# A change to a kernel

A Trainium2 kernel in raw Bass. Each change is traced through the code before it is run; then its result is given, and at the end why.

## The inputs

From the reference program:

~~~python
D_MODEL = 1024
BATCH = 1
SEQ = 1024
DEPTH = 1
CHUNK = 64
HEAD_DIM = 64
A_Q_HEADS = 8
A_KV_HEADS = 2
A_GROUP = A_Q_HEADS // A_KV_HEADS
WINDOW = 128
WIN_CHUNKS = WINDOW // CHUNK
KEY_SPAN = WIN_CHUNKS * CHUNK
B_HEADS = 4
B_V_DIM = 2 * HEAD_DIM
Q_BLOCK = 128
D_FF = 4 * D_MODEL
PLE_DIM = 256
NUM_BUCKETS = 32
MAX_DISTANCE = 128
N_BIAS_HEADS = A_Q_HEADS + B_HEADS
A_Q_W = A_Q_HEADS * HEAD_DIM
A_KV_W = A_KV_HEADS * HEAD_DIM
B_QK_W = B_HEADS * 2 * HEAD_DIM
B_V_W = B_HEADS * B_V_DIM
IN_W = A_Q_W + 2 * A_KV_W + 2 * B_QK_W + B_V_W
MIX_W = A_Q_W + B_V_W
EPS = 1e-6
kernel_name = "hybrid_swa_sink_diffattn_block"
_drawn_inputs = setup_inputs
def setup_inputs(seed: int = 0) -> dict:
    key = jax.random.key(seed)
    ks = jax.random.split(key, 20)
    f32 = jnp.float32
    nrm = lambda k, shape, s: jax.random.normal(k, shape, f32) * s
    gain = lambda k, shape: 1.0 + 0.05 * jax.random.normal(k, shape, f32)
    return {
        "x": nrm(ks[0], (BATCH, SEQ, D_MODEL), 1.0),
        "p": nrm(ks[1], (DEPTH, BATCH, SEQ, PLE_DIM), 1.0),
        "attn_norm_g": gain(ks[2], (DEPTH, D_MODEL)),
        "w_in": nrm(ks[3], (DEPTH, D_MODEL, IN_W), D_MODEL ** -0.5),
        "rel_bias": nrm(ks[4], (NUM_BUCKETS, N_BIAS_HEADS), 0.5),
        "sinks": nrm(ks[5], (DEPTH, A_Q_HEADS), 1.0),
        "lam_q1": nrm(ks[6], (DEPTH, HEAD_DIM), 0.1),
        "lam_k1": nrm(ks[7], (DEPTH, HEAD_DIM), 0.1),
        "lam_q2": nrm(ks[8], (DEPTH, HEAD_DIM), 0.1),
        "lam_k2": nrm(ks[9], (DEPTH, HEAD_DIM), 0.1),
        "subln_g": gain(ks[10], (DEPTH, B_V_DIM)),
        "w_out": nrm(ks[11], (DEPTH, MIX_W, D_MODEL), MIX_W ** -0.5),
        "mlp_norm_g": gain(ks[12], (DEPTH, D_MODEL)),
        "w_up": nrm(ks[13], (DEPTH, D_MODEL, D_FF), D_MODEL ** -0.5),
        "w_down": nrm(ks[14], (DEPTH, D_FF, D_MODEL), D_FF ** -0.5),
        "ple_norm_g": gain(ks[15], (DEPTH, D_MODEL)),
        "w_ple_gate": nrm(ks[16], (DEPTH, D_MODEL, D_MODEL), D_MODEL ** -0.5),
        "w_ple_proj": nrm(ks[17], (DEPTH, PLE_DIM, D_MODEL), PLE_DIM ** -0.5),
        "final_norm_g": gain(ks[18], (D_MODEL,)),
    }
def setup_inputs(seed=0):
    import zlib
    import numpy as np
    out = dict(_drawn_inputs(seed))
    spreads = {}
    factors = {'sinks': 8.0, 'lam_q1': 104.816, 'lam_k2': 101.248, 'ple_norm_g': 23.09, 'lam_k1': 2.943}
    for name, (base, spread) in spreads.items():
        noise = np.random.default_rng([zlib.crc32(name.encode()), seed]).standard_normal(out[name].shape)
        drawn = base * np.exp(spread * noise) if base else spread * noise
        out[name] = __import__('jax').numpy.asarray(drawn.astype(out[name].dtype))
    for name, factor in factors.items():
        out[name] = (out[name] * factor).astype(out[name].dtype)
    return out
~~~

## The kernel

This version passes the check below. Parts that the changes do not touch are left out, as marked.

~~~python
from contextlib import ExitStack
import numpy as np
import concourse.bass as bass
from concourse import mybir
ALU = mybir.AluOpType
ACT = mybir.ActivationFunctionType
F32 = mybir.dt.float32
F32R = mybir.dt.float32r
AX_X = mybir.AxisListType.X
P = 128
T = 1024
D = 1024
DT = D // P
TT = T // P
HALF = T // 2
HD = 64
A_HEADS, B_HEADS = 8, 4
CHUNKS = 8
# ... lines 19 to 28 left out
VA_BLOCK = {0: 13, 1: 19}
OUT0 = 24
# ... lines 31 to 43 stand in the diff
def k_block(h):
    return 1 if h == 0 else 3 * h + 1
# ... lines 46 to 95 left out
def build(nc, x, p, attn_norm_g, w_in, rel_bias, sinks, lam_q1, lam_k1, lam_q2, lam_k2, subln_g, w_out,
          mlp_norm_g, w_up, w_down, ple_norm_g, w_gate, w_ple, final_norm_g, onehot, out):
    ctx = ExitStack()
    with ctx:
# ... lines 100 to 104 left out
        def at(name, shape, dtype, offset):
            return nc.alloc_sbuf_tensor_at(name, shape, dtype, offset=offset)
        def sem(name):
            return ctx.enter_context(nc.semaphore(name))
        KB_ = 1024
        a_u = area(64 * KB_)
        a_h = area(36 * KB_)
        a_z = area(68 * KB_)
# ... lines 113 to 119 left out
        z_lo = at("z_lo", [P, DT * T], F32R, a_u)
        block_lo = [at(f"block_lo{n}", [P, T], F32R, a_u + (32 + 4 * n) * KB_) for n in range(8)]
# ... lines 122 to 146 left out
        q_hi = [at(f"q_hi{hh}", [P, T], F32R, a_z + o * KB_) for hh, o in enumerate((64, 20, 12, 64))]
        z_hi = at("z_hi", [P, DT * T], F32R, a_z)
        up_hi = at("up_hi", [P, 7 * 2 * T], F32R, a_z)
        block_hi = [at(f"block_hi{n}", [P, T], F32R, a_z + (56 + 4 * n) * KB_) for n in range(3)]
        t4_lo = at("t4_lo", [P, 2 * T], F32R, a_z + 56 * KB_)
        first_a12 = at("first_a12", [P, D], F32, a_z + 64 * KB_)
# ... lines 153 to 158 stand in the diff
        y_out = at("y_out", [P, TT * D], F32, a_z)
        w_raw = at("w_raw", [P, 2 * D], F32, a_ring)
        raw_x = [at("raw_x0", [P, D], F32, a_acc), at("raw_x1", [P, D], F32, a_sq)]
        w_hi = at("w_hi", [P, 2 * D], F32R, a_ring + 8 * KB_)
        w_lo = at("w_lo", [P, 2 * D], F32R, a_ring + 16 * KB_)
        rstd = at("rstd", [P, T], F32, a_rstd)
        diag = at("diag", [P, TT * P], F32, a_rstd)
        acc_mlp = at("acc_mlp", [P, T], F32, a_rstd)
        acc = at("acc", [P, T], F32, a_acc)
# ... lines 168 to 170 left out
        sqt = at("sqt", [P, T], F32, a_sq)
# ... lines 172 to 175 left out
        g_col = small("g_col", 33)
# ... lines 177 to 193 left out
        def bank(b, n=1):
            return ps[:, 512 * b:512 * (b + n)]
# ... lines 196 to 202 stand in the diff
            return (ORDER[k] + 1) * P
        def s_at(k, t):
# ... lines 205 to 219 left out
        raw_full = [sem("raw_full0"), sem("raw_full1")]
        hi_done, lo_done = sem("hi_done"), sem("lo_done")
        blk_done = sem("blk_done")
        ps_free = sem("ps_free")
# ... lines 224 to 259 left out
        act_hi, act_ok = sem("act_hi"), sem("act_ok")
        sq_t, sq_ok = sem("sq_t"), sem("sq_ok")
        z_pos, z_sq = sem("z_pos"), sem("z_sq")
        t_ok, s_dve, s_pool = sem("t_ok"), sem("s_dve"), sem("s_pool")
        op_hi, op_lo = sem("op_hi"), sem("op_lo")
        p_done, dn_free = sem("p_done"), sem("dn_free")
# ... lines 266 to 275 left out
        ple_done, gt_r, gt_s, gt_m = sem("ple_done"), sem("gt_r"), sem("gt_s"), sem("gt_m")
        h_gain = sem("h_gain")
        y_tr, y_act, y_dve = sem("y_tr"), sem("y_act"), sem("y_dve")
        half_mm, h_last, sq_last = sem("half_mm"), sem("h_last"), sem("sq_last")
# ... lines 280 to 282 left out
        def half_of(r):
            return slice(r * HALF, (r + 1) * HALF)
# ... lines 285 to 308 left out
        def up_product(c, n):
            return stage_block(2 * c, n)
        def product(c, n):
            return stage_block(2 * c + 1, n)
# ... lines 313 to 326 left out
        def down_bank(c, n, i):
            a, b, third, d = pairs_of(c)
            pair = ((a, d), (third, b))[n % 2][i // 2]
            return bank(2 * pair + i % 2)
        RAW = {B11: 0, T3: 1, B22: 2, B21: 3, T1: 4, T2: 5, T4: 6}
        B12_RAW, B11_LO = 1, 7
# ... lines 333 to 339 stand in the diff
        wup_v, wdown_v, wple_v = kview(w_up), kview(w_down), kview(w_ple)
        wout_a = w_out.rearrange("(k p) n -> p k n", p=HD)
        @block.sync
        def _(sp):
            def raw(s):
                return w_raw[:, s * D:(s + 1) * D].rearrange("p (k m) -> p k m", m=P)
            def load(b, s, src, wait=True):
                if wait:
                    sp.wait_ge(lo_done, b - 1)
                for k in range(0, DT, 4):
                    sp.dma_start(raw(s)[:, k:k + 4, :], src[:, k:k + 4, :]).then_inc(raw_full[s], 16)
            def load_in(b, col, wait=True):
                load(b, b % 2, win_v[:, :, col:col + P], wait)
            def load_v(hh):
                load_in(v_block(hh), 1792 + hh * P, wait=hh > 0)
            def load_k(hh):
                load_in(k_block(hh), 1280 + hh * P, wait=hh > 0)
# ... lines 357 to 452 left out
            def load_lo(c, i):
                m = stream(c, i)
                sp.dma_start(up_lo[:, m % 2 * 2 * T:(m % 2 + 1) * 2 * T].bitcast(F32), lo_save[i]).then_inc(lo_in[m % 2], 16)
# ... lines 456 to 466 left out
            sp.wait_ge(lo_done, OUT1 + 7)
            load_a11(0)
            sp.wait_ge(lo_done, OUT1 + 8)
# ... lines 470 to 476 left out
            for c in range(CHUNKS):
                g = 2 * c
                if c:
                    sp.wait_ge(blk_done, up_product(c, 0) + 1 - DONE0)
# ... lines 481 to 488 stand in the diff
                    load_lo(c, 3)
                else:
                    sp.wait_ge(b22_lo, 4)
                    save_lo(3, up_lo[:, 2 * T:4 * T])
                sp.wait_ge(lo_done, up_product(c, 3) + 1)
                if c == 0:
                    sp.wait_ge(sq_ok, 2 * DT + 1)
                load_a22(g + 1)
                sp.wait_ge(lo_done, up_product(c, 4) + 1)
                load_a21(g + 1)
                sp.wait_ge(blk_done, up_product(c, 3) + 1 - DONE0)
                if c == 0:
                    sp.wait_ge(lo_saved[2], 16)
                    sp.wait_ge(lo_saved[4], 16)
# ... lines 503 to 508 stand in the diff
                        sp.wait_ge(lo_saved[n], 16)
                load_lo(c + 1, 0)
                sp.wait_ge(blk_done, up_product(c, 6) + 1 - DONE0)
                load_lo(c + 1, 1)
                sp.wait_ge(s_pool, 2 * g + 4)
                sp.wait_ge(s_dve, 2 * g + 4)
                load_a11(g + 2)
                sp.wait_ge(lo_done, product(c, 4) + 1)
                load_a21(g + 2)
                sp.wait_ge(lo_done, product(c, 5) + 1)
# ... lines 519 to 540 stand in the diff
            sp.wait_ge(blk_done, GATE0 - DONE0)
            sp.dma_start(p_raw[:, :].rearrange("q (t m) -> q t m", m=PLE),
# ... lines 543 to 550 left out
            for t in range(TT - 1):
# ... lines 552 to 555 left out
                sp.dma_start(out[0, t * P:(t + 1) * P, :], y_out[:, t * D:(t + 1) * D]).then_inc(y_out_sp, 16)
            sp.wait_ge(y_out_sp, 16 * (TT - 1))
        @block.gpsimd
        def _(pool):
# ... lines 560 to 662 left out
            slot = [w_raw[:, 0:D], w_raw[:, D:2 * D]]
            def raw_lo(b, raw):
                s = b % 2
                pool.wait_ge(hi_done, b + 1)
                nc.gpsimd.tensor_tensor(w_lo[:, s * D:(s + 1) * D], raw, w_hi[:, s * D:(s + 1) * D].bitcast(F32),
                                        ALU.subtract).then_inc(lo_done, 1)
            def sum_s2(g):
                pool.wait_ge(s_dve, 2 * g + 1)
                pool.wait_ge(lo_done, stage_block(g, 0) + 1)
                nc.gpsimd.tensor_tensor(slot[0], s_sum[:, :], slot[0], ALU.subtract).then_inc(s_pool, 1)
            def sum_s4(g):
                x = 1 - a22_slot(g)
                pool.wait_ge(raw_x_full[x], 32 * (g + 1))
                pool.wait_ge(lo_done, stage_block(g, 2) + 1)
                a12 = raw_x[x] if g else first_a12
                nc.gpsimd.tensor_tensor(s_sum[:, :], a12[:, :], slot[0], ALU.subtract).then_inc(s_pool, 1)
            add_square(DT - 1)
            for j in range(DT):
                if j < DT - 2:
                    split_lo(OUT1 + j + 2, j % 2)
                elif j == DT - 2:
                    raw_lo(MLP0, slot[0])
                if j == DT - 1:
# ... lines 686 to 700 stand in the diff
                if c:
                    raw_lo(up_product(c, 0), slot[0])
                    sum_s2(g)
                    raw_lo(up_product(c, 1), s_sum[:, :])
                raw_lo(up_product(c, 2), slot[0])
# ... lines 706 to 708 left out
                else:
                    raw_lo(up_product(c, 3), a12[:, :])
# ... lines 711 to 713 left out
                raw_lo(up_product(c, 4), slot[1])
# ... lines 715 to 721 stand in the diff
                sum_s2(g)
                raw_lo(product(c, 1), s_sum[:, :])
                raw_lo(product(c, 2), slot[0])
                sum_s4(g)
# ... lines 726 to 745 stand in the diff
                pool.wait_ge(pw_hi, j + 1)
                w = slice(2 * s * P, (2 * s + 2) * P)
                nc.gpsimd.tensor_tensor(ple_lo[:, 2 * T + 2 * s * P:2 * T + (2 * s + 2) * P], pw_raw[:, w],
                                        ple_hi[:, 2 * T + 2 * s * P:2 * T + (2 * s + 2) * P].bitcast(F32),
                                        ALU.subtract).then_inc(pw_lo, 1)
# ... lines 751 to 763 left out
        def _(act):
# ... lines 765 to 768 left out
            slot = [w_raw[:, 0:D], w_raw[:, D:2 * D]]
# ... lines 770 to 948 left out
            def slot_hi(b, s, n):
                act.wait_ge(raw_full[s], raw_count(n))
                raw_hi(b, slot[s])
# ... lines 952 to 963 left out
            for n, j in enumerate(OUT_ORDER):
# ... lines 965 to 973 left out
                if n % 2 == 0:
# ... lines 975 to 977 left out
                    nc.scalar.activation(b12_bank(j), h[:, j * T + HALF:(j + 1) * T], ACT.Copy,
                                         scale=g_col[:, 8 + j:9 + j]).then_inc(b12_ok, 1)
# ... lines 980 to 995 left out
            def round_block(dst, raw, ready, n):
                act.wait_ge(ready, n)
                nc.scalar.copy(dst[:, :], raw).then_inc(op_hi, 1)
            def square_hidden(c, m, raw, to):
                act.wait_ge(z_pos, 4 * c + m + 1)
                nc.scalar.activation(to, raw[:, :], ACT.Square).then_inc(z_sq, 1)
            def round_down(c, n, ready, count):
                if n >= 3:
                    act.wait_ge(blk_done, product(c, n - 3) + 1 - DONE0)
                _, _, third, d = pairs_of(c)
# ... lines 1006 to 1010 left out
            def copy_first(c):
                a, b, _, _ = pairs_of(c)
                act.wait_ge(blk_done, up_product(c, 0) + 1 - DONE0)
                if c:
                    act.wait_ge(dn_free, 32 * (c - 1) + 30)
                    nc.scalar.copy(bank(2 * b, 2), bank(2 * a, 2)).then_inc(up_copied, 1)
                else:
                    nc.scalar.copy(bank(2 * a, 2), bank(2 * b, 2)).then_inc(up_copied, 1)
            def copy_third(c):
# ... lines 1020 to 1025 stand in the diff
                last = c == CHUNKS - 1
                if c:
                    sum_hi(up_product(c, 1), s_sum[:, :], s_dve, 2 * g + 1)
                copy_first(c)
                if c:
                    sum_hi(up_product(c, 2), slot[0], s_pool, 2 * g + 1)
# ... lines 1032 to 1036 left out
                sum_hi(up_product(c, 5), s_sum[:, :], s_pool, 2 * g + 2)
                square_hidden(c, 0, r11, r11[:, :])
                if c == 0:
                    act.wait_ge(lo_saved[4], 16)
# ... lines 1041 to 1048 stand in the diff
                _, _, _, d = pairs_of(c)
                square_hidden(c, 2, r12, bank(2 * d, 2))
                round_down(c, 1, t_ok, 4 * c + 2)
                sum_hi(product(c, 1), s_sum[:, :], s_dve, 2 * g + 1)
                round_down(c, 2, t_ok, 4 * c + 3)
                square_hidden(c, 3, r21, r21[:, :])
                sum_hi(product(c, 2), slot[0], s_pool, 2 * g + 1)
                round_down(c, 3, z_sq, 4 * c + 2)
                sum_hi(product(c, 3), s_sum[:, :], s_pool, 2 * g + 2)
                round_down(c, 4, t_ok, 4 * c + 3)
                sum_hi(product(c, 4), slot[1], s_dve, 2 * g + 2)
# ... lines 1060 to 1092 stand in the diff
                act.wait_ge(pw_full[s], 8 * (j - s + 2))
                nc.scalar.copy(ple_hi[:, 2 * T + 2 * s * P:2 * T + (2 * s + 2) * P],
                               pw_raw[:, 2 * s * P:(2 * s + 2) * P]).then_inc(pw_hi, 1)
            for s in range(2):
                split_pw_hi(s, s, wait=False)
            act.wait_ge(ple_tr, 1)
            nc.scalar.copy(ple_hi[:, 0:T], bank(4, 2)).then_inc(ple_hi_ok, 1)
            take_rstd(3, 6)
            act.wait_ge(ple_tr, 2)
            nc.scalar.copy(ple_hi[:, T:2 * T], bank(6, 2)).then_inc(ple_hi_ok, 1)
            def sigmoid(n, s):
                act.wait_ge(gt_r, n + 1)
# ... lines 1105 to 1116 stand in the diff
                        final_gain(2 * i + s - 2)
            sigmoid(DT - 2, 0)
            for j in range(DT - 4, DT - 1):
                final_gain(j)
            for r in range(2):
                act.wait_ge(gt_r, DT + r)
                tj = temp[1][:, half_of(r)]
                nc.scalar.activation(tj, tj, ACT.Sigmoid).then_inc(gt_s, 1)
                act.wait_ge(h_last, r + 1)
                nc.scalar.activation(temp[0][:, half_of(r)],
                                     h[:, (DT - 1) * T + r * HALF:(DT - 1) * T + (r + 1) * HALF], ACT.Copy,
                                     scale=g_col[:, 24 + DT - 1:24 + DT]).then_inc(h_gain, 1)
            for t in Y_ACT:
                act.wait_ge(pow_ok, 4 + t // 4)
                act.wait_ge(y_tr, t + 1)
                nc.scalar.activation(y_out[:, t * D:(t + 1) * D], y_banks(t), ACT.Copy,
                                     scale=rs8[:, t:t + 1]).then_inc(y_act, 1)
# ... lines 1134 to 1137 left out
        def _(pe):
# ... lines 1139 to 1145 left out
            def wblock(b, pair, xh, xl, ready=None, base_=0, hooks=None):
                s = b % 2
                pe.wait_ge(lo_done, b + 1)
                for k in range(DT):
                    if hooks and k in hooks:
                        hooks[k]()
                    if ready is not None:
                        pe.wait_ge(ready, base_ + k + 1)
                    w0 = s * D + k * P
                    mm = passes(w_hi[:, w0:w0 + P], w_lo[:, w0:w0 + P], xh, xl, k, pair, k == 0, k == DT - 1)
                mm.then_inc(blk_done, 1)
            def half_step(bank_, s, half, k, xh, xl, first, last):
                w0 = s * D + k * P
                wh, wl = w_hi[:, w0:w0 + P], w_lo[:, w0:w0 + P]
                x0 = slice(k * T + half * HALF, k * T + (half + 1) * HALF)
                if xh is None:
                    xh, xl, x0 = u_hi[half], u_lo[half], slice(k * HALF, (k + 1) * HALF)
                for n, (w, xx) in enumerate(((wh, xh), (wh, xl), (wl, xh))):
                    mm = nc.tensor.matmul(bank(bank_), w, xx[:, x0], start=(first and n == 0), stop=(last and n == 2))
                return mm
            def half_block(s, half, ks, xh=None, xl=None, pair=None):
                pair = 2 * s if pair is None else pair
                for k in ks:
                    mm = half_step(pair + half, s, half, k, xh, xl, k == 0, k == DT - 1)
                return mm
# ... lines 1171 to 1237 left out
            def score_b(u):
# ... lines 1239 to 1245 left out
                for c in range(0, n, HALF):
                    w = min(HALF, n - c)
                    for m, (qq, kk) in enumerate(((qh, kh), (ql, kh), (qh, kl))):
                        for t in range(2):
                            rows, s0 = slice(t * HD, (t + 1) * HD), s_at(k, t) + c
# ... lines 1251 to 1281 left out
            def score_a(v):
# ... lines 1283 to 1297 left out
                for jj in range(2):
                    for g in range(2):
                        rows, c = slice(g * HD, (g + 1) * HD), s_a(v) + g * HALF + jj * 256
# ... lines 1301 to 1365 left out
            def part_a(q):
# ... lines 1367 to 1376 left out
                for n in o_share(q - 12):
                    j, step = o_step(n)
# ... lines 1379 to 1409 left out
            def sums(n, bank_, squares, missing=0):
                pe.wait_ge(sq_ok, (DT + 1) * n + DT - missing)
                for t in range(TT):
                    o = bank_ * 512 + t
                    mm = nc.tensor.matmul(ps[:, o:o + 1], squares[:, t * P:(t + 1) * P], ones[:, 0:1], start=True,
                                          stop=True)
                mm.then_inc(stat, 1)
            def step(o, w0, s, xh, xl, first, last, onto=False):
                wh, wl = w_hi[:, s * D + w0:s * D + w0 + P], w_lo[:, s * D + w0:s * D + w0 + P]
                for m, (w, xx) in enumerate(((wh, xh), (wh, xl), (wl, xh))):
                    mm = nc.tensor.matmul(o, w, xx, start=(first and m == 0), stop=(last and m == 2),
                                          skip_group_check=onto)
                return mm
# ... lines 1423 to 1460 left out
            def products(c, n):
                b = product(c, n)
                x = (B11, T1, T2, B22, T3, T4, B21)[n]
                xh, xl = block_hi[n % 3], block_lo[RAW[x] if n else B11_LO]
                pe.wait_ge(lo_done, b + 1)
                pe.wait_ge(op_lo, 7 * c + n + 1)
                for i in range(4):
                    if n < 2 and i in (0, 2):
                        if (n, i) == (0, 2):
                            pe.wait_ge(op_lo, 7 * c + 2)
                        elif (n, i) == (1, 0):
                            pe.wait_ge(t_ok, 4 * c + 4)
                        else:
                            pe.wait_ge(z_pos, 4 * c + (1, 4)[n])
                    elif n in (2, 3, 4, 5):
                        pe.wait_ge(dn_free, 32 * c + 4 * (n - 2) + i + 1)
                    elif n == 6:
                        pe.wait_ge(dn_free, 32 * c + 16 + 2 * i + 2)
                    for kk in range(2):
# ... lines 1480 to 1495 stand in the diff
                        pe.wait_ge(t_lo, 16)
                        sums(1, 5, acc_mlp)
                    if (c, n) == (0, 3):
                        up_products(c, n, range(1))
                        spread(2, 4)
# ... lines 1501 to 1531 stand in the diff
                mm.then_inc(ple_done, 1)
            def turn_ple(k):
# ... lines 1534 to 1537 left out
                mm.then_inc(ple_tr, 1)
            def turn_second():
# ... lines 1540 to 1550 stand in the diff
            pe.wait_ge(ple_lo_ok, 2)
            ple(0, 0, free=False)
            ple(1, 1, free=False)
            for j in range(2, DT - 2):
                gate_block(j)
                ple(j, j % 2)
# ... lines 1557 to 1563 stand in the diff
                    mm = nc.tensor.transpose(ps[:, o + j * P:o + (j + 1) * P], src, ident[:, :])
                return mm
# ... lines 1566 to 1576 stand in the diff
                    mm = nc.tensor.matmul(ps[:, 6 * 512 + TT + t:6 * 512 + TT + t + 1], sqt[:, t * P:(t + 1) * P],
                                          ones[:, 0:1], start=True, stop=True)
# ... lines 1579 to 1583 left out
            pe.wait_ge(gt_r, DT + 1)
# ... lines 1585 to 1595 left out
        def _(dve):
# ... lines 1597 to 1717 left out
            def lo_a(v):
                j0 = 2 * (v % 2)
                hi, lo = u_tokens(u_hi, v // 2, j0, j0 + 2), u_tokens(u_lo, v // 2, j0, j0 + 2)
# ... lines 1721 to 1723 left out
            def take_out(j, half):
                b = JOB_BANK[f"O{j}", half]
                hj = h[:, j * T + half * HALF:j * T + (half + 1) * HALF]
# ... lines 1727 to 1822 left out
            for hh in range(B_HEADS):
                for k in range(TT):
                    if (hh, k) == (3, 7):
                        dve.wait_ge(bias_ok, 3)
# ... lines 1827 to 1845 stand in the diff
                diagonals(n)
                dve.wait_ge(rstd_ok, n)
            def gained_rest(x, i, j, half, out_at, hi_ok, n, out_ok):
                o = up_hi_at(x) + i * HALF
                dve.wait_ge(hi_ok, n)
                nc.vector.scalar_tensor_tensor(out=up_lo[:, out_at:out_at + HALF],
                                               in0=h[:, j * T + half * HALF:j * T + (half + 1) * HALF],
                                               scalar=g_col[:, 8 + j:9 + j], in1=up_hi[:, o:o + HALF].bitcast(F32),
                                               op0=ALU.mult, op1=ALU.subtract).then_inc(out_ok, 1)
            def token_sum(i, n):
                x = T_ORDER[n]
                out = bank(T_BANK[x])
                g0, g4 = g_col[:, 8 + i:9 + i], g_col[:, 12 + i:13 + i]
# ... lines 1859 to 1883 left out
            def sum_s1(g):
                x = a22_slot(g)
                dve.wait_ge(raw_full[1], raw_count(g))
                dve.wait_ge(raw_x_full[x], 32 * (g + 1))
                if g:
                    dve.wait_ge(lo_done, stage_block(g - 1, 5 if g % 2 else 3) + 1)
                nc.vector.tensor_tensor(s_sum[:, :], w_raw[:, D:2 * D], raw_x[x][:, :], ALU.add).then_inc(s_dve, 1)
# ... lines 1891 to 1895 left out
            def first_s2():
                dve.wait_ge(s_dve, 1)
                dve.wait_ge(lo_done, MLP0 + 1)
                nc.vector.tensor_tensor(w_raw[:, 0:D], s_sum[:, :], w_raw[:, 0:D], ALU.subtract).then_inc(s_pool, 1)
# ... lines 1900 to 1903 left out
            for n, j in enumerate(OUT_ORDER):
# ... lines 1905 to 1913 left out
                else:
                    for m in range(1, 4):
# ... lines 1916 to 1927 stand in the diff
                for i in range(4):
                    gained_rest(B21, i, i + 4, 0, i * HALF, b21_hi, i + 1, b21_lo)
                dve.wait_ge(stat, 1)
                mean_square(2, ps[:, 5 * 512:5 * 512 + TT])
                dve.wait_ge(blk_done, up_product(0, 1) + 1 - DONE0)
# ... lines 1933 to 1935 left out
            def plus_third(c, to, n):
                a, b, third, d = pairs_of(c)
                dve.wait_ge(blk_done, up_product(c, n) + 1 - DONE0)
                dve.wait_ge(up_third, c + 1)
                if c:
                    dve.wait_ge(dn_free, 32 * c)
                nc.vector.tensor_tensor(bank(2 * to, 2), bank(2 * b, 2), block_raw[RAW[T4]][:, :], ALU.subtract
                                        ).then_inc(up_sum, 1)
            def hidden(c, m, pair, half, raw):
                z = bank(2 * pair, 2).rearrange("p (i t) -> p i t", t=HALF)
                to = raw[:, :].rearrange("p (i t) -> p i t", t=HALF)
                r = rstd[:, half_of(half)].unsqueeze(1).to_broadcast([P, 2, HALF])
                nc.vector.scalar_tensor_tensor(out=to, in0=z, scalar=0.0, in1=r, op0=ALU.max,
                                               op1=ALU.mult).then_inc(z_pos, 1)
            def rest(count, lo, raw, hi):
                dve.wait_ge(op_hi, count)
                nc.vector.tensor_tensor(block_lo[lo][:, :], raw, hi[:, :].bitcast(F32), ALU.subtract).then_inc(op_lo, 1)
            def rest_of(c, n):
                _, _, third, d = pairs_of(c)
# ... lines 1955 to 1959 left out
            def gather(c, n):
                d0 = 32 * c + 4 * n if n < 5 else 32 * c + 4 * n + 4
                for i in range(4):
# ... lines 1963 to 1982 left out
                    for hq in to:
                        nc.vector.tensor_tensor(hq, o, hq, ALU.add).then_inc(dn_free, 1)
            for c in range(CHUNKS):
                a, b, third, d = pairs_of(c)
                g = 2 * c
                last = c == CHUNKS - 1
# ... lines 1989 to 1992 left out
                    dve.wait_ge(rstd_ok, 2)
# ... lines 1994 to 2019 stand in the diff
                block_sum(third2, r22[:, :], d2)
                dve.wait_ge(t_ok, 4 * c + 2)
                block_sum(block_raw[RAW[T3]][:, :], third2, r11[:, :])
                rest_of(c, 1)
                dve.wait_ge(blk_done, up_product(c, 6) + 1 - DONE0)
                hidden(c, 3, b, 0, r21)
                rest_of(c, 2)
                dve.wait_ge(z_sq, 4 * c + 4)
# ... lines 2028 to 2035 left out
                rest_of(c, 5)
# ... lines 2037 to 2048 stand in the diff
                nc.vector.tensor_tensor(ple_lo[:, k * T:(k + 1) * T], bank(4 + 2 * k, 2),
                                        ple_hi[:, k * T:(k + 1) * T].bitcast(F32), ALU.subtract).then_inc(ple_lo_ok, 1)
            def gate(j, s):
# ... lines 2052 to 2058 stand in the diff
                dve.wait_ge(gt_m, j + 1)
                nc.vector.tensor_tensor(hj, hj, tj, ALU.add).then_inc(ps_free, 1)
            for j in range(DT - 2):
                gate(j, j % 2)
            gate(DT - 2, 0)
# ... lines 2064 to 2070 stand in the diff
                hj = h[:, (DT - 1) * T + r * HALF:(DT - 1) * T + (r + 1) * HALF]
                dve.wait_ge(gt_s, DT + r)
                dve.wait_ge(ple_done, DT)
# ... lines 2074 to 2080 stand in the diff
                c = slice(4 * r, 4 * r + 4)
                dve.wait_ge(stat, 4 + r)
                nc.vector.scalar_tensor_tensor(out=mean[:, c], in0=ps[:, 6 * 512 + TT + 4 * r:6 * 512 + TT + 4 * r + 4],
                                               scalar=1.0 / D, in1=mean_b[:, c], op0=ALU.mult,
                                               op1=ALU.add).then_inc(mean_ok, 1)
            def scaled_out(t):
                dve.wait_ge(pow_ok, 4 + t // 4)
                dve.wait_ge(y_tr, t + 1)
                nc.vector.tensor_scalar(y_out[:, t * D:(t + 1) * D], y_banks(t), rs8[:, t:t + 1], None,
                                        ALU.mult).then_inc(y_dve, 1)
# ... lines 2091 to 2093 left out
            nc.vector.tensor_scalar(mean_b[:, :], ps[:, 6 * 512:6 * 512 + TT], 1.0 / D, EPS, ALU.mult,
                                    ALU.add).then_inc(part_ok, 1)
# ... lines 2096 to 2123 left out
~~~

## The check

Each version is built for the chip and then run in the instruction-level simulator with its race detector on. The run must end, and the outputs must be finite and agree with the reference within bounds. A version can fail by a data race, a semaphore race, a deadlock, NaN or inf, wrong values, a read of memory that it has not written, or a refusal by the build. The simulator fills memory that was never written with NaN and refuses most reads of bytes that still belong to an earlier tile. The race detector takes semaphore waits and drains, with what follows from them, as order. Queue order serves between TensorE's matmuls and transposes, except in the row-tile case below; on another engine it does not order a compute instruction's write after an earlier compute instruction's read, whatever the distance. It also counts as data races, when nothing orders them, two engines on one PSUM bank and 32-partition quadrant, reads included; two matmuls from different row tiles of one tiling mode into one bank and quadrant; and two Pool instructions in which different Q7 cores both read or both write the same 16 partitions, the cores being counted from each operand's start partition. A wait on an engine's compute instruction covers its earlier compute instructions. Most reads of SBUF or PSUM bytes last written under another tensor's name are refused, padding included.

## Change 1, to the kernel above

~~~diff
--- before.py
+++ after.py
@@ -31,13 +31,16 @@
 OUT1 = OUT0 + DT
 MLP0 = OUT1 + DT
 LAST_STAGE = 2 * CHUNKS - 1
-GATE0 = MLP0 + 7 * LAST_STAGE + 4
+GATE0 = MLP0 + 14 * CHUNKS
 DONE0 = MLP0 - 2
 ORDER = (0, 7, 1, 6, 2, 5, 3, 4)
 B11, T1, T2, B22, T3, T4, B21 = range(7)
 UP = (B11, T1, T2, B21, T3, B22, T4)
 STREAMED = (B11, T1, B21, B22, T4)
 OUT_ORDER = (0, 4, 1, 5, 2, 6, 3, 7)
+DN0 = 32 * (CHUNKS - 1)
+PIECES = [(e, 1, DN0 + 13 + e) for e in range(4)] + [(4 + i, 1, DN0 + 18 + 2 * i) for i in range(4)]
+PIECES += [(4 + i, 0, DN0 + 25 + i) for i in range(4)] + [(e, 0, DN0 + 29 + e) for e in range(4)]
 Y_DVE, Y_ACT = (2, 4, 6), (0, 1, 3, 5, 7)
 def v_block(h):
     return 0 if h == 0 else 3 * h
@@ -153,6 +156,8 @@
         s_sum = at("s_sum", [P, D], F32, a_h + 32 * KB_)
         ple_hi = at("ple_hi", [P, 2 * T + 4 * P], F32R, a_z + 32 * KB_)
         ple_lo = at("ple_lo", [P, 2 * T + 4 * P], F32R, a_z + 42 * KB_)
+        acc_g = at("acc_g", [P, T], F32, a_z + 42 * KB_)
+        sq_g = at("sq_g", [P, T], F32, a_z + 46 * KB_)
         p_raw = at("p_raw", [P, TT * PLE], F32, a_z + 52 * KB_)
         pw_raw = at("pw_raw", [P, 4 * P], F32, a_z + 60 * KB_)
         temp = [at("temp0", [P, T], F32, a_z + 64 * KB_), at("temp1", [P, T], F32, a_h + 32 * KB_)]
@@ -196,7 +201,7 @@
         def b12_bank(i):
             return bank((2, 3, 2, 5)[i])
         def y_banks(t):
-            return bank((0, 4, 2)[t % 3], 2)
+            return bank((2, 4, 0)[t % 3], 2)
         def x_banks(t):
             return bank((4, 6, 0, 2, 4, 6, 4, 6)[t], 2)
         def keys_b(k):
@@ -333,7 +338,6 @@
         T_BANK = {T1: 0, T3: 1, T2: 4, T4: 5}
         T_ORDER = (T1, T3, T2, T4)
         r11, r12, r22, r21 = (block_raw[n] for n in (RAW[B11], B12_RAW, RAW[B22], RAW[B21]))
-        LAST = 7 * (CHUNKS - 1)
         def kview(w):
             return w.rearrange("(k p) n -> p k n", p=P)
         win_v, wout_v, wgate_v = kview(w_in), kview(w_out), kview(w_gate)
@@ -481,8 +485,6 @@
                     load_lo(c, 2)
                 sp.wait_ge(s_pool, 2 * g + 2)
                 sp.wait_ge(s_dve, 2 * g + 2)
-                if c == CHUNKS - 1:
-                    break
                 load_a11(g + 1)
                 if c:
                     sp.wait_ge(blk_done, up_product(c, 1) + 1 - DONE0)
@@ -503,6 +505,8 @@
                 load_lo(c, 4)
                 sp.wait_ge(lo_done, up_product(c, 6) + 1)
                 load_a12(g + 1)
+                if c == CHUNKS - 1:
+                    break
                 sp.wait_ge(blk_done, up_product(c, 5) + 1 - DONE0)
                 if c == 0:
                     for n in (0, 1, 3):
@@ -519,22 +523,10 @@
                 load_a22(g + 2)
                 sp.wait_ge(lo_done, product(c, 6) + 1)
                 load_a12(g + 2)
-            def load_last(n):
-                rows = wdown_v[:, 4 * (CHUNKS - 1):4 * CHUNKS, 2 * n * P:2 * (n + 1) * P]
-                sp.dma_start(w_raw[:, (n % 2) * D:(n % 2 + 1) * D].rearrange("p (k m) -> p k m", m=2 * P), rows
-                             ).then_inc(raw_full[n % 2], 32)
-            load_last(0)
-            sp.wait_ge(blk_done, up_product(CHUNKS - 1, 1) + 1 - DONE0)
-            load_lo(CHUNKS - 1, 3)
-            sp.wait_ge(lo_done, up_product(CHUNKS - 1, 4) + 1)
-            load_last(1)
-            sp.wait_ge(blk_done, up_product(CHUNKS - 1, 3) + 1 - DONE0)
-            load_lo(CHUNKS - 1, 4)
-            for n in range(2, 4):
-                sp.wait_ge(lo_done, product(CHUNKS - 1, n - 2) + 1)
-                load_last(n)
-            for s in range(2):
-                load(GATE0 + s, s, wgate_v[:, :, s * P:(s + 1) * P])
+            sp.wait_ge(s_pool, 4 * CHUNKS)
+            load(GATE0, 0, wgate_v[:, :, 0:P], wait=False)
+            sp.wait_ge(lo_done, product(CHUNKS - 1, 4) + 1)
+            load(GATE0 + 1, 1, wgate_v[:, :, P:2 * P], wait=False)
             def load_pw(j, s):
                 sp.dma_start(pw_raw[:, 2 * s * P:(2 * s + 2) * P].rearrange("p (k m) -> p k m", m=P),
                              wple_v[:, :, bass.ds(j * P, P)]).then_inc(pw_full[s], 16)
@@ -686,15 +678,21 @@
                     raw_lo(MLP0 + 1, s_sum[:, :])
                 add_square(DT + j)
             def square(b, j, n, clears):
-                pool.wait_ge(ps_free, DT + j + 1)
-                pool.wait_ge(sq_ok, DT + n + clears)
+                pool.wait_ge(ps_free, j + 1)
+                pool.wait_ge(sq_ok, 2 * DT + n + clears)
                 hj = h[:, bass.ds(j * T, T)]
                 nc.gpsimd.tensor_tensor(sqt[:, :], hj, hj, ALU.mult).then_inc(sq_t, 1)
-                pool.wait_ge(sq_t, DT + n + 1)
+                pool.wait_ge(sq_t, 2 * DT + n + 1)
                 nc.gpsimd.tensor_tensor(acc[:, :], acc[:, :], sqt[:, :], ALU.add).then_inc(sq_ok, 1)
             def clear_acc(stats):
                 pool.wait_ge(stat, stats)
                 nc.gpsimd.memset(acc[:, :], 0.0).then_inc(sq_ok, 1)
+            def add_pieces(q):
+                for n in range(4 * q, 4 * q + 4):
+                    a = acc_g[:, half_of(PIECES[n][1])]
+                    pool.wait_ge(sq_t, 2 * DT + n + 1)
+                    pool.wait_ge(sq_ok, 2 * DT + 2 + n)
+                    nc.gpsimd.tensor_tensor(a, a, sq_g[:, half_of(n % 2)], ALU.add).then_inc(sq_ok, 1)
             for c in range(CHUNKS):
                 g = 2 * c
                 a22, a12 = raw_x[a22_slot(g)], raw_x[1 - a22_slot(g)] if c else first_a12
@@ -715,7 +713,8 @@
                 raw_lo(up_product(c, 5), s_sum[:, :])
                 raw_lo(up_product(c, 6), a22[:, :])
                 if c == CHUNKS - 1:
-                    break
+                    pool.wait_ge(blk_done, up_product(c, 6) + 1 - DONE0)
+                    nc.gpsimd.memset(acc_g[:, :], 0.0).then_inc(sq_ok, 1)
                 g += 1
                 a22, a12 = raw_x[a22_slot(g)], raw_x[1 - a22_slot(g)]
                 raw_lo(product(c, 0), slot[0])
@@ -726,20 +725,13 @@
                 raw_lo(product(c, 3), s_sum[:, :])
                 raw_lo(product(c, 4), slot[1])
                 raw_lo(product(c, 5), a22[:, :])
+                if c == CHUNKS - 1:
+                    add_pieces(0)
                 raw_lo(product(c, 6), a12[:, :])
-            def add_tile(e):
-                pool.wait_ge(sq_t, 2 * DT + e + 1)
-                pool.wait_ge(sq_ok, 2 * DT + 2 + e)
-                nc.gpsimd.tensor_tensor(acc[:, :], acc[:, :], sqt[:, :], ALU.add).then_inc(sq_ok, 1)
-            nc.gpsimd.memset(acc[:, :], 0.0).then_inc(sq_ok, 1)
-            for n in range(4):
-                raw_lo(product(CHUNKS - 1, n), slot[n % 2])
-                if n:
-                    add_tile(2 * n - 2)
-                    add_tile(2 * n - 1)
             for s in range(2):
+                add_pieces(1 + s)
                 raw_lo(GATE0 + s, slot[s])
-                add_tile(DT - 2 + s)
+            add_pieces(3)
             clear_acc(2)
             root(3)
             def split_pw_lo(j, s):
@@ -1020,6 +1012,15 @@
                 _, _, third, _ = pairs_of(c)
                 act.wait_ge(blk_done, up_product(c, 1) + 1 - DONE0)
                 nc.scalar.copy(block_raw[RAW[T4]][:, :], bank(2 * third, 2)).then_inc(up_third, 1)
+            def gate_pieces(q):
+                for n in range(4 * q, 4 * q + 4):
+                    e, r, final = PIECES[n]
+                    o = slice(e * T + r * HALF, e * T + (r + 1) * HALF)
+                    act.wait_ge(dn_free, final)
+                    nc.scalar.activation(z_hi[:, o], h[:, o], ACT.Copy, scale=g_col[:, 16 + e:17 + e]).then_inc(act_hi, 1)
+                    if n >= 2:
+                        act.wait_ge(sq_ok, 2 * DT + 1 + n)
+                    nc.scalar.activation(sq_g[:, half_of(n % 2)], h[:, o], ACT.Square).then_inc(sq_t, 1)
             for c in range(CHUNKS):
                 g = 2 * c
                 a22, a12 = a22_slot(g), 1 - a22_slot(g)
@@ -1041,8 +1042,6 @@
                 round_down(c, 0, z_sq, 4 * c + 1)
                 sum_hi(up_product(c, 6), raw_x[a22][:, :], raw_x_full[a22], 32 * (g + 1))
                 square_hidden(c, 1, r22, r22[:, :])
-                if last:
-                    break
                 g += 1
                 a22, a12 = a22_slot(g), 1 - a22_slot(g)
                 slot_hi(product(c, 0), 0, g)
@@ -1060,33 +1059,15 @@
                 round_down(c, 5, t_ok, 4 * c + 4)
                 sum_hi(product(c, 5), raw_x[a22][:, :], raw_x_full[a22], 32 * (g + 1))
                 round_down(c, 6, z_sq, 4 * c + 4)
+                if last:
+                    gate_pieces(0)
                 sum_hi(product(c, 6), raw_x[a12][:, :], raw_x_full[a12], 32 * (g + 1))
-                slot_hi(up_product(c + 1, 0), 0, g + 1)
-            round_block(block_hi[1], r22[:, :], z_sq, 4 * CHUNKS - 2)
-            slot_hi(product(CHUNKS - 1, 0), 0, LAST_STAGE)
-            square_hidden(CHUNKS - 1, 2, r12, r12[:, :])
-            round_block(block_hi[2], r12[:, :], z_sq, 4 * CHUNKS - 1)
-            slot_hi(product(CHUNKS - 1, 1), 1, LAST_STAGE)
-            square_hidden(CHUNKS - 1, 3, r21, r21[:, :])
-            round_block(block_lo[RAW[T1]], r21[:, :], z_sq, 4 * CHUNKS)
-            def gained_hi(e):
-                act.wait_ge(ps_free, e + 1)
-                nc.scalar.activation(z_hi[:, e * T:(e + 1) * T], h[:, e * T:(e + 1) * T], ACT.Copy,
-                                     scale=g_col[:, 16 + e:17 + e]).then_inc(act_hi, 1)
-            def square_tile(e):
-                act.wait_ge(sq_ok, 2 * DT + 2 + e)
-                nc.scalar.activation(sqt[:, :], h[:, e * T:(e + 1) * T], ACT.Square).then_inc(sq_t, 1)
-            for e in range(DT):
-                gained_hi(e)
-                square_tile(e)
-                if e == 1:
-                    slot_hi(product(CHUNKS - 1, 2), 0, LAST_STAGE + 1)
-                if e == 3:
-                    slot_hi(product(CHUNKS - 1, 3), 1, LAST_STAGE + 1)
-                if e == 5:
-                    slot_hi(GATE0, 0, LAST_STAGE + 2)
-                if e == 7:
-                    slot_hi(GATE0 + 1, 1, LAST_STAGE + 2)
+                if not last:
+                    slot_hi(up_product(c + 1, 0), 0, g + 1)
+            for s in range(2):
+                gate_pieces(1 + s)
+                slot_hi(GATE0 + s, s, LAST_STAGE + 1)
+            gate_pieces(3)
             def split_pw_hi(j, s, wait=True):
                 if wait:
                     act.wait_ge(ple_done, j - 1)
@@ -1105,12 +1086,12 @@
                 tj = temp[s][:, :]
                 nc.scalar.activation(tj, tj, ACT.Sigmoid).then_inc(gt_s, 1)
             def final_gain(j):
-                act.wait_ge(sq_t, 3 * DT + j + 1)
+                act.wait_ge(sq_t, 4 * DT + j + 1)
                 hj = h[:, j * T:(j + 1) * T]
                 nc.scalar.activation(hj, hj, ACT.Copy, scale=g_col[:, 24 + j:25 + j]).then_inc(h_gain, 1)
             for i in range(DT // 2 - 1):
                 for s in range(2):
-                    slot_hi(GATE0 + 2 * i + s + 2, s, LAST_STAGE + 3 + i)
+                    slot_hi(GATE0 + 2 * i + s + 2, s, LAST_STAGE + 2 + i)
                     sigmoid(2 * i + s, s)
                     split_pw_hi(2 * i + s + 2, s)
                     if 2 * i + s >= 2:
@@ -1480,16 +1461,6 @@
                         mm = step(down_bank(c, n, i), kk * HALF + i * P, b % 2, xh[:, half_of(kk)], xl[:, half_of(kk)],
                                   n in (0, 1, 5, 6) and kk == 0, kk == 1, n in (2, 3, 4))
                     mm.then_inc(p_done if i < 3 else blk_done, 1)
-            def last_tile(e, row, halves, kks=range(2)):
-                b = product(CHUNKS - 1, e // 2)
-                hi = ((block_hi[0], block_hi[2]), (block_lo[RAW[T1]], block_hi[1]))[row]
-                lo = ((block_lo[B11_LO], block_lo[B12_RAW]), (block_lo[RAW[B21]], block_lo[RAW[B22]]))[row]
-                for half in halves:
-                    for kk in kks:
-                        k = 2 * row + kk
-                        mm = step(bank(2 * (e % 4) + half), k * 2 * P + e % 2 * P, b % 2, hi[half][:, half_of(kk)],
-                                  lo[half][:, half_of(kk)], k == 0, k == 3)
-                return mm
             for c in range(CHUNKS):
                 for n in range(7):
                     if (c, n) == (0, 2):
@@ -1501,31 +1472,12 @@
                         up_products(c, n, range(1, 2))
                     else:
                         up_products(c, n)
-                if c < CHUNKS - 1:
-                    for n in range(7):
-                        products(c, n)
-            pe.wait_ge(lo_done, product(CHUNKS - 1, 0) + 1)
-            pe.wait_ge(op_lo, LAST + 3)
-            for e in range(2):
-                pe.wait_ge(z_pos, 4 * (CHUNKS - 1) + 1 + e)
-                last_tile(e, 0, range(2))
-                last_tile(e, 1, range(1, 2))
-            pe.wait_ge(op_lo, LAST + 4)
-            for e in range(2):
-                last_tile(e, 1, range(1)).then_inc(blk_done if e else p_done, 1)
-            for e in range(2, DT):
-                if e % 2 == 0:
-                    pe.wait_ge(lo_done, product(CHUNKS - 1, e // 2) + 1)
-                if e < 4:
-                    pe.wait_ge(z_pos, 4 * (CHUNKS - 1) + 1 + e)
-                else:
-                    pe.wait_ge(ps_free, e - 3)
-                last_tile(e, 0, range(2))
-                last_tile(e, 1, range(2)).then_inc(blk_done if e % 2 else p_done, 1)
+                for n in range(7):
+                    products(c, n)
             def ple(j, s, free=True):
                 pe.wait_ge(pw_lo, j + 1)
                 if free:
-                    pe.wait_ge(ps_free, DT + j - 1)
+                    pe.wait_ge(ps_free, j - 1)
                 for k in range(2):
                     w0 = 2 * T + (2 * s + k) * P
                     mm = passes(ple_hi[:, w0:w0 + P], ple_lo[:, w0:w0 + P], ple_hi, ple_lo, k, 4 + 2 * s, k == 0, k == 1)
@@ -1540,11 +1492,24 @@
                 pe.wait_ge(rstd_ok, 3)
                 turn_ple(1)
             def gate_block(j, ready=None, hooks=None):
-                pe.wait_ge(ps_free, DT + j - 1 if j >= 2 else 5 + j)
-                wblock(GATE0 + j, 2 * (j % 2), z_hi, z_lo, ready, 0, hooks)
-            gate_block(0, act_ok)
-            sums(2, 6, acc)
+                if j >= 2:
+                    pe.wait_ge(ps_free, j - 1)
+                else:
+                    pe.wait_ge(dn_free, DN0 + (26, 30)[j])
+                wblock(GATE0 + j, 2 - 2 * (j % 2), z_hi, z_lo, ready, 0, hooks)
+            def first_gate():
+                pe.wait_ge(lo_done, GATE0 + 1)
+                pe.wait_ge(dn_free, DN0 + 26)
+                for half, ks in ((1, range(DT)), (0, (4, 5, 6, 7, 0, 1, 2, 3))):
+                    for n, k in enumerate(ks):
+                        pe.wait_ge(act_ok, n + 1 + (0 if half else DT))
+                        mm = half_step(2 + half, GATE0 % 2, half, k, z_hi, z_lo, n == 0, n == DT - 1)
+                mm.then_inc(blk_done, 1)
+            first_gate()
+            pe.wait_ge(dn_free, DN0 + 28)
+            sums(2, 6, acc_g, missing=-DT)
             pe.wait_ge(ple_in, 16)
+            pe.wait_ge(dn_free, DN0 + 32)
             turn_ple(0)
             pe.wait_ge(mean_ok, 3)
             gate_block(1, hooks={3: lambda: spread(3, 6), 5: turn_second})
@@ -1557,7 +1522,7 @@
             gate_block(DT - 2)
             ple(DT - 2, 0)
             def turn_y(t, js):
-                o = (0, 4, 2)[t % 3] * 512
+                o = (2, 4, 0)[t % 3] * 512
                 pe.wait_ge(h_gain, DT + t // 4)
                 for j in js:
                     src = h[:, j * T + t * P:j * T + (t + 1) * P] if j < DT - 1 else temp[0][:, t * P:(t + 1) * P]
@@ -1566,11 +1531,11 @@
             ple(DT - 1, 1)
             pe.wait_ge(lo_done, GATE0 + DT)
             ws = (GATE0 + DT - 1) % 2
-            half_block(ws, 0, range(DT), z_hi, z_lo, 2).then_inc(half_mm, 1)
-            half_block(ws, 1, range(0, 4), z_hi, z_lo, 2)
+            half_block(ws, 0, range(DT), z_hi, z_lo, 0).then_inc(half_mm, 1)
+            half_block(ws, 1, range(0, 4), z_hi, z_lo, 0)
             pe.wait_ge(gt_m, DT)
-            sums(3, 6, acc, missing=1)
-            half_block(ws, 1, range(4, DT), z_hi, z_lo, 2).then_inc(half_mm, 1)
+            sums(3, 6, acc, missing=1 - DT)
+            half_block(ws, 1, range(4, DT), z_hi, z_lo, 0).then_inc(half_mm, 1)
             def last_sums(r):
                 pe.wait_ge(sq_last, r + 1)
                 for t in range(4 * r, 4 * r + 4):
@@ -1827,19 +1792,14 @@
                     step_b(hh, k)
             for v in range(N_SLOT):
                 step_a(v)
-            def residual(e):
-                hj = h[:, e * T:(e + 1) * T]
-                if e % 2:
-                    dve.wait_ge(blk_done, product(CHUNKS - 1, e // 2) + 1 - DONE0)
-                else:
-                    dve.wait_ge(p_done, 21 * (CHUNKS - 1) + e // 2 + 1)
-                nc.vector.tensor_tensor(hj, bank(2 * (e % 4), 2), hj, ALU.add).then_inc(ps_free, 1)
-            def gained_lo(j, g0, n):
-                dve.wait_ge(act_hi, n + 1)
-                nc.vector.scalar_tensor_tensor(out=z_lo[:, bass.ds(j * T, T)], in0=h[:, bass.ds(j * T, T)],
-                                               scalar=g_col[:, bass.ds(g0 + j, 1)],
-                                               in1=z_hi[:, bass.ds(j * T, T)].bitcast(F32), op0=ALU.mult,
-                                               op1=ALU.subtract).then_inc(act_ok, 1)
+            def gate_rest(q):
+                for n in range(4 * q, 4 * q + 4):
+                    e, r, _ = PIECES[n]
+                    o = slice(e * T + r * HALF, e * T + (r + 1) * HALF)
+                    dve.wait_ge(act_hi, n + 1)
+                    nc.vector.scalar_tensor_tensor(out=z_lo[:, o], in0=h[:, o], scalar=g_col[:, 16 + e:17 + e],
+                                                   in1=z_hi[:, o].bitcast(F32), op0=ALU.mult,
+                                                   op1=ALU.subtract).then_inc(act_ok, 1)
             def token_norm(n, bank_):
                 dve.wait_ge(stat, n - 1)
                 mean_square(n, ps[:, bank_ * 512:bank_ * 512 + TT])
@@ -1916,12 +1876,6 @@
                         token_sum(j - 4, m)
                     for m in range(1, 4):
                         sum_rest(j - 4, m)
-            def gained_lo(j, g0, n):
-                dve.wait_ge(act_hi, n + 1)
-                nc.vector.scalar_tensor_tensor(out=z_lo[:, bass.ds(j * T, T)], in0=h[:, bass.ds(j * T, T)],
-                                               scalar=g_col[:, bass.ds(g0 + j, 1)],
-                                               in1=z_hi[:, bass.ds(j * T, T)].bitcast(F32), op0=ALU.mult,
-                                               op1=ALU.subtract).then_inc(act_ok, 1)
             def first_blocks():
                 dve.wait_ge(blk_done, up_product(0, 0) + 1 - DONE0)
                 dve.wait_ge(lo_saved[0], 16)
@@ -1994,26 +1948,15 @@
                 plus_third(c, d, 2)
                 dve.wait_ge(blk_done, up_product(c, 3) + 1 - DONE0)
                 hidden(c, 0, a, 0, r11)
-                if not last:
-                    sum_s1(g + 1)
+                sum_s1(g + 1)
                 rest_of(c, 0)
                 dve.wait_ge(up_sum, 2 * c + 1)
                 plus_third(c, third, 4)
                 dve.wait_ge(up_sum, 2 * c + 2)
                 hidden(c, 1, third, 1, r22)
-                if last:
-                    dve.wait_ge(z_sq, 4 * c + 2)
-                    rest(LAST + 2, RAW[B22], r22[:, :], block_hi[1])
                 dve.wait_ge(blk_done, up_product(c, 5) + 1 - DONE0)
                 hidden(c, 2, d, 1, r12)
                 dve.wait_ge(z_sq, 4 * c + 3)
-                if last:
-                    rest(LAST + 3, B12_RAW, r12[:, :], block_hi[2])
-                    dve.wait_ge(blk_done, up_product(c, 6) + 1 - DONE0)
-                    hidden(c, 3, b, 0, r21)
-                    dve.wait_ge(z_sq, 4 * c + 4)
-                    rest(LAST + 4, RAW[B21], r21[:, :], block_lo[RAW[T1]])
-                    break
                 d2, third2 = bank(2 * d, 2), bank(2 * third, 2)
                 block_sum(d2, d2, r11[:, :])
                 dve.wait_ge(t_ok, 4 * c + 1)
@@ -2037,12 +1980,16 @@
                 gather(c, 3)
                 rest_of(c, 6)
                 gather(c, 4)
-                sum_s1(g + 2)
+                if not last:
+                    sum_s1(g + 2)
+                else:
+                    gate_rest(0)
                 gather(c, 5)
+                if last:
+                    gate_rest(1)
                 gather(c, 6)
-            for e in range(DT):
-                residual(e)
-                gained_lo(e, 16, e)
+            for q in range(2, 4):
+                gate_rest(q)
             token_norm(3, 6)
             for k in range(2):
                 dve.wait_ge(ple_hi_ok, k + 1)
@@ -2052,7 +1999,7 @@
                 tj = temp[s][:, :]
                 hj = h[:, bass.ds(j * T, T)]
                 dve.wait_ge(blk_done, GATE0 - DONE0 + j + 1)
-                nc.vector.tensor_tensor(tj, bank(2 * s, 2), rstd[:, :], ALU.mult).then_inc(gt_r, 1)
+                nc.vector.tensor_tensor(tj, bank(2 - 2 * s, 2), rstd[:, :], ALU.mult).then_inc(gt_r, 1)
                 dve.wait_ge(gt_s, j + 1)
                 dve.wait_ge(ple_done, j + 1)
                 nc.vector.tensor_tensor(tj, bank(4 + 2 * s, 2), tj, ALU.mult).then_inc(gt_m, 1)
@@ -2064,7 +2011,7 @@
             def last_gate(r):
                 c = slice(r * HALF, (r + 1) * HALF)
                 dve.wait_ge(half_mm, r + 1)
-                nc.vector.tensor_tensor(temp[1][:, half_of(r)], bank(2 + r), rstd[:, c],
+                nc.vector.tensor_tensor(temp[1][:, half_of(r)], bank(r), rstd[:, c],
                                         ALU.mult).then_inc(gt_r, 1)
             def last_residual(r):
                 tj = temp[1][:, half_of(r)]
@@ -2074,7 +2021,7 @@
                 nc.vector.tensor_tensor(tj, bank(6 + r), tj, ALU.mult).then_inc(gt_m, 1)
                 dve.wait_ge(gt_m, DT + r)
                 nc.vector.tensor_tensor(hj, hj, tj, ALU.add).then_inc(h_last, 1)
-                dve.wait_ge(sq_ok, 3 * (DT + 1) + DT - 1)
+                dve.wait_ge(sq_ok, 3 * (DT + 1) + 2 * DT - 1)
                 dve.wait_ge(h_last, r + 1)
                 nc.vector.tensor_tensor(sqt[:, r * HALF:(r + 1) * HALF], hj, hj, ALU.mult).then_inc(sq_last, 1)
             def last_mean(r):
~~~

### Trace

1. Hunks in order.
 - Constants: `GATE0 = MLP0 + 14 * CHUNKS`, `DN0`, `PIECES`.
 - SBUF: `acc_g` and `sq_g`, 4 KiB each, at a_z+42 and a_z+46 KiB.
 - `y_banks` and `turn_y` order becomes (2, 4, 0). `LAST` goes.
 - SP: chunk 7 now loads a11, a22, a21 and a12 of stage 15. `load_last` goes. The two gate loads get waits of their own on `s_pool` and `lo_done`.
 - Pool: `square` counts move, `add_pieces` is new, `acc_g` gets a memset, `add_tile` goes.
 - ACT: `gate_pieces` replaces `gained_hi` and `square_tile`. Chunk 7 runs the full product path. Slot counts move by one.
 - PE: `last_tile` goes, `products` runs for chunk 7, `first_gate` is new, gate banks swap.
 - DVE: `gate_rest` replaces `residual` and `gained_lo`. Chunk 7 runs all gathers and `sum_s1(g + 1)`. Last-gate banks swap.

2. Block numbers. OUT0 = 24, OUT1 = 32, MLP0 = 40, GATE0 = 152. Stage 15 ends at `product(7, 6)` = 40 + 105 + 6 = 151, so the gate follows without a gap. `first_gate` gives one `blk_done`, as `wblock` did. Closed.

3. Raw slot counts. Stage 15 is now an ordinary stage, so its slot loads are number 15 and the first gate pair is number 16 = `LAST_STAGE + 1`. Later gates use `LAST_STAGE + 2 + i`. The old code had one more load per slot. Closed.

4. `sq_ok`. The first two norms leave 17, and the memset makes 18. Piece n waits for `2 * DT + 2 + n` = 18 + n and raises it to 19 + n. The sixteenth gives 34. `sums(2, 6, acc_g, missing=-DT)` waits for 18 + 8 + 8 = 34. `clear_acc(2)` makes 35, and seven later squares make 42: `sums(3, ..., missing=1 - DT)` asks 27 + 8 + 7 = 42, and `last_residual` asks 42. For reuse of `sq_g`, ACT piece n waits for 17 + n, which is the add of piece n-2. Closed. `sq_t` gets 16 rather than 8, which the new `2 * DT` and `4 * DT` offsets match.

5. Are pieces taken before `h` is final? `gather` starts at d0 = 0, 4, 8, 12, 16, 24, 28, so n=4 makes eight increments. The marks 13+e, 18+2i, 25+i, 29+e are the steps of n=3, the second steps of n=4, then n=5 and n=6. This agrees with the Winograd form: the accumulated B22 product ends the upper-right quadrant, T3 the lower-right, T4 the lower-left, B21 the upper-left. The inner target list is left out, but no printed line contradicts it.

6. Piece order at the PE. `first_gate` half 1 uses k 0..7 with `act_ok` 1..8, and half 0 uses 4..7, 0..3 with 9..16. `PIECES` has that same order. Closed.

7. PSUM. n=5 writes (third, b), n=6 writes (a, d). `first_gate` writes banks 2, 3 after mark 26 (third drained), the sums use bank 6 after 28 (b), gate 1 uses banks 0, 1 after 30 (a), `turn_ple(0)` uses banks 4, 5 after 32 (d). This fits third=1, b=3, a=0, d=2; `pairs_of` is left out. The last gate now uses banks 0, 1 and `y_banks(0)` banks 2, 3, swapped together.

8. Buffers. `up_hi` covers a_z 0..56 KiB, and `acc_g` is cleared after the last up product's `blk_done`. `z_hi` (0..32) is written after marks 13 and later, which follow those matmuls. `sq_g` is written before it is read through `sq_t`. `ple_lo` comes over both later, behind `token_norm(3, 6)` and its `stat` wait. Closed.

9. Deadlock? ACT `gate_pieces(0)` needs mark 16 and the Pool adds. Pool reaches `add_pieces(0)` after `raw_lo(product(7, 5))`, whose hi part ACT issued earlier. `gate_rest(0)` needs `act_hi` 4, and marks up to 24 precede it. `gather(6)` needs `product(7, 6)`, whose weights ACT splits before `gate_pieces(1)`. No cycle.

10. The gate loads on SP:
 `sp.wait_ge(s_pool, 4 * CHUNKS)` then `load(GATE0, 0, ..., wait=False)`.
 This DMA writes `w_raw[:, 0:D]`, slot 0. `s_pool` 32 is `sum_s4(15)` on Pool. Earlier Pool reads and ACT's split of `product(7, 2)` are covered. Is every other reader of slot 0 finished?
 `sum_s1` gives S1 = slot 1 + A22. `sum_s2` writes slot 0 = S1 - A11 while waiting only for `s_dve` 2g+1. `product(c, 4)` is split from `slot[1]` after `s_dve` 2g+2, so a DVE instruction puts S3 = A11 - A21 there. A11 is gone from slot 0 once `sum_s2` has run, and `sum_s2` does not wait for 2g+2; S3 is therefore formed from S2, as A22 - S2, reading slot 0. Its body is left out, but the arithmetic fixes the operand. The ordinary refill of the same slot agrees: `sp.wait_ge(s_pool, 2 * g + 4)` and `sp.wait_ge(s_dve, 2 * g + 4)` both precede `load_a11(g + 2)`. The new gate load has only the first.

11. Does `s_pool` 32 imply `s_dve` 32? `sum_s4(15)` waits for `raw_x_full` and for `lo_done` of `product(7, 2)`. That needs ACT's split, after `square_hidden(c, 3, ...)`, hence DVE's `hidden(c, 3, b, 0, r21)`, and PE through at most `product(7, 0)` if the hi buffer is reused two blocks on. The S3 instruction of stage 15 is not in the printed DVE run from `sum_s1(g + 1)` to `hidden(c, 3)`, so it stands after `hidden`, among the omitted lines before `rest_of(c, 5)`. Nothing in the chain to `s_pool` 32 waits for it. `raw_lo(product(7, 4))`, which does wait for it, comes after `sum_s4` on Pool.
 So SP may issue the DMA while DVE still reads slot 0. The Trainium skill's overview says engines run in parallel and are ordered only through semaphores.

12. The second load waits for `lo_done` of `product(7, 4)`, which covers slot 1's S3 and its split. That order holds, but it comes after the first load has already been issued.

13. Weighing. Counts, banks, piece order and progress close. The remaining fault is the unordered pair: the SP load of `GATE0` into slot 0 against the DVE read for S3 of stage 15. The missing `s_dve` wait makes it a data race for the detector whatever the timing. The reservation is the omitted body of the S3 sum. The forecast is a data race.

Verdict before the run: it fails with a data race (chance of passing: 17 in 100).

### Result

The version failed with a data race.

~~~text
RaceCondition: Single-core race (core 0)
WRITE(w_raw_135) without proper synchronization with prior op READ(w_raw_135) which is DVE instruction #882, but this WRITE is only synchronized with DVE instructions through #874. The current op is SDMA packets on HWDGE queue of SP (qSPDynamicHW) engines 0,1,2,3,4,5,6,7,8,9,10,11,12,13,14,15 (#242 on engine 0).
Prior Instruction I-11221 : DVE TensorTensor wait:S[s_dve]>=31 out=[dt.float32@w_raw_135_set+1024:[[2048, 128], [1, 1024]]] in=[dt.float32@raw_x0_136_set:[[1024, 128], [1, 1024]], dt.float32@w_raw_135_set:[[2048, 128], [1, 1024]]] op=AluOpType.subtract  update:S[s_dve]++1
Current Instruction I-594 :  SP DMACopy wait:S[s_pool]>=32 out=[dt.float32@w_raw_135_set:[[2048, 128], [128, 4], [1, 128]]] in=[dt.float32@in_w_ple_gate_set:[[1024, 128], [131072, 4], [1, 128]]] queue=qSPDynamicHW mode=Copy oob_is_err=True cce_op=AluOpType.bypass single_packet=False ant_dge_precooked=True  update:S[raw_full0]+=16
~~~

## Trying a fix

Steps 10 and 11 found it: the `GATE0` load waits for `s_pool` 32 alone, while DVE #882, which raises `s_dve` from 31 to 32, still reads slot 0. The repair must supply `s_dve` 32 before the DMA, as the ordinary refill does.

~~~diff
--- before.py
+++ after.py
@@ -525,4 +525,5 @@
                 load_a12(g + 2)
             sp.wait_ge(s_pool, 4 * CHUNKS)
+            sp.wait_ge(s_dve, 4 * CHUNKS)
             load(GATE0, 0, wgate_v[:, :, 0:P], wait=False)
             sp.wait_ge(lo_done, product(CHUNKS - 1, 4) + 1)
~~~

Stage 15 gives `s_dve` its 31st and 32nd increments, so a wait for 32 covers the read by DVE #882. That instruction needs neither gate load, so no cycle arises, and the slot 1 load already follows `lo_done` of `product(7, 4)`. No count moves. The risk is a second fault behind the first one, in the reused `z_hi` and `up_hi` bytes or in the bank pairs that rest on omitted lines. Chance of passing: 77 in 100.

The patched version passed the check.

The pass confirms that the missing DVE wait was the only fault the check met. The patch cures it. It gives up only the chance to issue the first gate load between `s_pool` 32 and `s_dve` 32, an overlap that the hazard forbids. The second gate load is already ordered by `lo_done` of `product(7, 4)`, so no other place needs mending. The patched version was not run on a chip.

## Why change 1 failed

The rule, which rests on the code and on the message, is that a refill must be ordered after every engine's read of its slot, and a count from one engine serves for another's read only if the engine that raised it was itself ordered after that read. Before the change, chunk 7 left its DVE loop at `break`, so the S3 sum of stage 15 was never formed there, and every earlier stage kept the ordinary pair of waits.

The Trainium skill's overview calls unsynchronised concurrent access to the same memory a real hazard. On a chip, gate weights could enter S3 if DVE lagged (not run).

The trace in hindsight. The trace reached the cause as reported, and steps 10 and 11 decided it. The recounts hold: GATE0 152, `sq_ok` 34 and 42, 2 * 14 + 4 = 32. Step 10's "waiting only for `s_dve` 2g+1" leaves out the wait of `sum_s2` for `lo_done` of `stage_block(g, 0)`, which does not order S3.

S3's operand and place rested on left-out lines. The message settles the operand (`raw_x0` minus slot 0, out to slot 1) and that the read is not covered by the load's wait. Steps 5 and 7 rested on the unprinted `gather` targets and `pairs_of`; the pass of the patched version, which adds one wait, supports their closing.

To carry over. When a loop's last trip is extended and its tail refill rewritten, keep the new refill ordered after every engine that still reads the slot. Leave out a wait that guarded the ordinary refill only where another wait is shown to imply it or the read that it guarded is never formed.
